# A change to a kernel

A Trainium2 kernel in Tile. Each change is traced through the code before it is run; then its result is given, and at the end why.

## The inputs

From the reference program:

~~~python
D_MODEL = 1024
BATCH = 1
SEQ = 1024
DEPTH = 2
A_HEADS = 4
A_DK = 64
A_DV = 128
B_HEADS = 4
B_DK = 128
B_DV = 128
B_CONV = 5
C_WIDTH = 512
C_CONV = 31
D_HEADS = 8
D_DH = 64
D_GROUPS = ((128, 1), (512, 4), (2048, 16))
REL_BUCKETS = 32
REL_MAX_DIST = 1024
CHUNK = 64
EPS = 1e-6
NEG = -1e30
MIX_EVEN = A_HEADS * A_DV + B_HEADS * B_DV
MIX_ODD = C_WIDTH + D_HEADS * D_DH
B_QKV = B_HEADS * (2 * B_DK + B_DV)
EVEN_SPLITS = (A_HEADS * A_DK, A_HEADS * A_DK, A_HEADS * A_DV, A_HEADS * A_DV, 4 * A_HEADS, B_QKV, 4 * B_HEADS, MIX_EVEN)
ODD_SPLITS = (C_WIDTH, C_WIDTH, D_HEADS * D_DH, D_HEADS * D_DH, D_HEADS * D_DH, MIX_ODD)
EVEN_IN = sum(EVEN_SPLITS)
ODD_IN = sum(ODD_SPLITS)
N_EVEN = (DEPTH + 1) // 2
N_ODD = DEPTH // 2
kernel_name = 'bidir_hybrid_mlstm_gdn_conformer_dilated'
_drawn_inputs = setup_inputs
def setup_inputs(seed: int = 0) -> dict:
    key = jax.random.key(seed)
    ks = jax.random.split(key, 24)
    f32 = jnp.float32
    def nrm(k, shape, sd):
        return jax.random.normal(k, shape, f32) * sd
    forget_b = jnp.linspace(3.0, 6.0, A_HEADS, dtype=f32)
    m_gate_b = jnp.concatenate([nrm(ks[6], (N_EVEN, 2, A_HEADS), 0.1), forget_b + nrm(ks[7], (N_EVEN, 2, A_HEADS), 0.1)], axis=1)
    dt = jnp.exp(jax.random.uniform(ks[8], (N_EVEN, 2, B_HEADS), f32, math.log(1e-3), math.log(1e-1)))
    dt_bias = dt + jnp.log(-jnp.expm1(-dt))
    a_log = jnp.log(jax.random.uniform(ks[9], (N_EVEN, 2, B_HEADS), f32, 1.0, 16.0))
    return {
        'x': nrm(ks[0], (BATCH, SEQ, D_MODEL), 1.0),
        'c': nrm(ks[1], (BATCH, D_MODEL), 1.0),
        'norm_g': 1.0 + nrm(ks[2], (DEPTH, D_MODEL), 0.02),
        'ada_w': nrm(ks[3], (DEPTH, D_MODEL, 3 * D_MODEL), D_MODEL ** -0.5),
        'ada_b': nrm(ks[4], (DEPTH, 3 * D_MODEL), 0.02),
        'ev_w_in': nrm(ks[5], (N_EVEN, D_MODEL, EVEN_IN), D_MODEL ** -0.5),
        'ev_m_gate_b': m_gate_b,
        'ev_dn_dt_bias': dt_bias,
        'ev_dn_a_log': a_log,
        'ev_dn_conv_w': nrm(ks[10], (N_EVEN, B_CONV, B_QKV), B_CONV ** -0.5),
        'ev_m_norm_g': 1.0 + nrm(ks[11], (N_EVEN, A_HEADS * A_DV), 0.02),
        'ev_dn_norm_g': 1.0 + nrm(ks[12], (N_EVEN, B_HEADS * B_DV), 0.02),
        'ev_w_out': nrm(ks[13], (N_EVEN, MIX_EVEN, D_MODEL), MIX_EVEN ** -0.5),
        'od_w_in': nrm(ks[14], (N_ODD, D_MODEL, ODD_IN), D_MODEL ** -0.5),
        'od_dw_w': nrm(ks[15], (N_ODD, C_CONV, C_WIDTH), C_CONV ** -0.5),
        'od_dw_b': nrm(ks[16], (N_ODD, C_WIDTH), 0.02),
        'od_ln_g': 1.0 + nrm(ks[17], (N_ODD, C_WIDTH), 0.02),
        'od_ln_b': nrm(ks[18], (N_ODD, C_WIDTH), 0.02),
        'od_w_out': nrm(ks[19], (N_ODD, MIX_ODD, D_MODEL), MIX_ODD ** -0.5),
        'rel_bias': nrm(ks[20], (REL_BUCKETS, D_HEADS), 0.5),
        'final_g': 1.0 + nrm(ks[21], (D_MODEL,), 0.02),
    }
def setup_inputs(seed=0):
    import zlib
    import numpy as np
    out = dict(_drawn_inputs(seed))
    spreads = {}
    factors = {'norm_g': 3.313,
     'ev_m_norm_g': 8.0,
     'ev_dn_norm_g': 8.0,
     'od_dw_b': 8.0,
     'od_ln_g': 8.0,
     'od_ln_b': 8.0,
     'final_g': 2.746}
    for name, (base, spread) in spreads.items():
        noise = np.random.default_rng([zlib.crc32(name.encode()), seed]).standard_normal(out[name].shape)
        drawn = base * np.exp(spread * noise) if base else spread * noise
        out[name] = jnp.asarray(drawn.astype(out[name].dtype))
    for name, factor in factors.items():
        out[name] = (out[name] * factor).astype(out[name].dtype)
    return out
~~~

## The kernel

This version passes the check below. Parts that the changes do not touch are left out, as marked.

~~~python
from contextlib import ExitStack
import numpy as np
import concourse.bass as bass
import concourse.tile as tile
from concourse import mybir
from concourse.masks import make_identity
from concourse._compat import with_exitstack
F32 = mybir.dt.float32
F32R = mybir.dt.float32r
AF = mybir.ActivationFunctionType
ALU = mybir.AluOpType
AX = mybir.AxisListType
PSUM = bass.MemoryType.PSUM
DRAM = bass.MemoryType.DRAM
P = 128
T = 1024
D = 1024
KT = 8
NCH = 8
# ... lines 20 to 43 left out
def trunk(ctx, tc, x, c, norm_g, ada_w, ada_b, ev_w_in, ev_m_gate_b, ev_dn_dt_bias, ev_dn_a_log,
# ... lines 45 to 47 left out
    def pool(name, bufs, space=None):
# ... lines 49 to 55 left out
    psb = pool("psb", 1, PSUM)
    U = pool("pu", 1).tile([P, 8448], F32, name="U")
    def part_of(t_, off, shape):
        n = 1
        for k in shape:
            n *= k
        ap = t_[:, off:off + n]
        if len(shape) == 2:
            return ap.rearrange("p (a b) -> p a b", b=shape[1])
        if len(shape) == 3:
            return ap.rearrange("p (a b c) -> p a b c", b=shape[1], c=shape[2])
        return ap
    def sl(off, *shape):
        return part_of(U, off, shape)
    def ring(off, n, *shape, of=None):
        size = 1
        for k in shape:
            size *= k
        i = 0
        while True:
            yield part_of(U if of is None else of, off + (i % n) * size, shape)
            i += 1
# ... lines 78 to 85 stand in the diff
        return ap.bitcast(F32)
    def low():
        return tc.high_priority(-100000)
    def behind(ins, first):
        tc.add_manual_dep(ins, first.name, mybir.DependencyInfo(mybir.DependencyClass.NoSync, mybir.DependencyReason.DATA),
# ... lines 91 to 94 left out
    def nm(s):
        uid[0] += 1
        return f"{s}_{uid[0]}"
    def htile(name):
        return wk.tile([P, 512], F32, tag="h", name=nm(name), bufs=3)
    def half(hf):
        return slice(hf * 512, hf * 512 + 512)
    def mm(o, l, r, s, e, shared=False):
        return nc.tensor.matmul(o, lhsT=l, rhs=r, start=s, stop=e, skip_group_check=shared).ins
# ... lines 104 to 107 left out
    diag4 = cst.tile([P, P], F32, name="diag4")
    nc.vector.memset(diag4, 0.0)
    for g in range(4):
        nc.vector.memset(diag4[32 * g:32 * g + 32, 32 * g:32 * g + 32], 1.0)
# ... lines 112 to 116 left out
    def tr(o, i):
        k = i.shape[0]
        nc.tensor.transpose(o, i, ident[:k, :k])
# ... lines 120 to 133 left out
    def load_ada(c0, tag):
        r = []
        for k2 in range(2):
            shape = [P, 4, 256]
            t_ = page(nm("ada"), shape, tag=tag) if tag else next(ada_r)
# ... lines 139 to 142 left out
    b_ = bank("vecps")
    tr(b_[:, 0:P], vst)
# ... lines 145 to 153 left out
    def ada_sum(tiles, name):
        acc = next(acc_r)
        for k in range(KT):
            w_ = tiles[k // 4][:, k % 4, :]
            if k == 0:
                nc.vector.tensor_scalar(out=acc, in0=w_, scalar1=cs[:, 0:1], scalar2=None, op0=ALU.mult)
# ... lines 160 to 167 stand in the diff
        nc.vector.tensor_tensor(out=modc[l][:, b0:b0 + n], in0=ps[:, 0:n], in1=vec[:, C_AB + 24 * l + b0:C_AB + 24 * l + b0 + n], op=ALU.add)
    def fold(l, k0, n):
        nc.vector.scalar_tensor_tensor(out=gs[l][:, k0:k0 + n], in0=modc[l][:, 8 + k0:8 + k0 + n], scalar=1.0,
                                       in1=vec[:, C_NG + 8 * l + k0:C_NG + 8 * l + k0 + n], op0=ALU.add, op1=ALU.mult)
    def token_rms(xt, junk):
        ss = wk.tile([P, 1], F32, tag="ss", name=nm("ss"), bufs=4)
        r = wk.tile([P, 1], F32, tag="rr", name=nm("rr"), bufs=4)
# ... lines 175 to 178 left out
    def to_hT(l, xns, ks, hT):
        hhi, hlo = hT
        for k in ks:
            ps = bank(nm("hps"), tag="B")
            for i, xn in enumerate(xns):
                tr(ps[:, i * P:(i + 1) * P], xn[:, k * P:(k + 1) * P])
            h = htile("h")
# ... lines 186 to 194 left out
    def wsplit(w_ap, name, own=False):
# ... lines 196 to 206 left out
        nc.scalar.copy(out=hi, in_=raw)
# ... lines 208 to 215 left out
    def project(w, hT, name, use):
        for hf in range(2):
            ps = ibank(nm(name))
# ... lines 219 to 223 left out
    ada = [[]]
    for i in range(2):
        load_x(2 * i)
        load_x(2 * i + 1)
        ada[0].append(load_ada(1024 * i, "h"))
    wgr = sl(6656, KT, 32)
# ... lines 230 to 241 left out
            nc.vector.tensor_scalar(out=xts[ti], in0=xts[ti], scalar1=r, scalar2=None, op0=ALU.mult)
    for ti in range(4):
# ... lines 244 to 250 stand in the diff
                          in_=wgr.rearrange("p k (g c) -> p k g c", g=4))
    nc.scalar.copy(out=wghi, in_=zg)
    nc.gpsimd.tensor_tensor(out=wglo, in0=zg, in1=f(wghi), op=ALU.subtract)
    group = [(wghi, wglo)]
    for h in range(2):
        group.append(wsplit(w0[:, 2064 + h * P:2064 + h * P + P], "dk", h == 1))
        if h == 0:
            ada.append([load_ada(c0 + 256, "h") for c0 in (0, 1024)])
    for ti in range(4, 8):
        load_x(ti)
    for g in range(2, 4):
        ada.append([load_ada(c0 + 256 * g, "k" if g == 3 and c0 else None) for c0 in (0, 1024)])
    cwst = sl(7040, P)
# ... lines 264 to 275 left out
    gps = [[], []]
    def first(g, hf):
# ... lines 278 to 284 stand in the diff
    columns(1)
    first(1, 0)
    for ti in range(4, 8):
        scale_x(ti)
    first(0, 1)
    first(1, 1)
    columns(2)
    first(2, 0)
    columns(3)
    first(2, 1)
    first(3, 0)
    first(3, 1)
    cw = cst.tile([P, 60], F32, name="cw")
    b_ = bank("cwps", tag="B")
    tr(b_[:, 0:P], cwst)
# ... lines 300 to 312 left out
    ssq = cst.tile([P, NCH, 4], F32, name="ssq")
    ivr = cst.tile([P, NCH, 4], F32, name="ivr")
    def conv_in():
        xp = page(nm("xp"), (P, T + 4))
# ... lines 317 to 319 left out
    def conv5(xp, cidx, y):
        w_ = lambda j: cw[:, j * 12 + cidx:j * 12 + cidx + 1]
        nc.vector.tensor_scalar(out=y, in0=xp[:, 0:T], scalar1=w_(0), scalar2=None, op0=ALU.mult)
        for j in range(1, 5):
            nc.vector.scalar_tensor_tensor(out=y, in0=xp[:, j:j + T], scalar=w_(j), in1=y, op0=ALU.mult, op1=ALU.add)
        nc.scalar.activation(out=xp[:, 0:T], in_=y, func=AF.Tanh, scale=0.5)
        nc.vector.scalar_tensor_tensor(out=y, in0=xp[:, 0:T], scalar=1.0, in1=y, op0=ALU.add, op1=ALU.mult)
    def conv5s(xp, cidx, y):
        for hf in range(2):
# ... lines 329 to 336 left out
    def squares(b_, ss, q, h):
        junk = wk.tile([P, P], F32, tag="junk", name=nm("junk"))
        for i in range(4):
            nc.scalar.activation(out=junk, in_=b_[:, i * P:(i + 1) * P], func=AF.Square,
                                 accum_out=ss[:, q * 4 + i, h:h + 1])
    def turn(src, q, tag="t"):
        b_ = bank(nm("turn"), tag=tag)
        for i in range(4):
            tr(b_[:, i * P:(i + 1) * P], src[:, (q * 4 + i) * P:(q * 4 + i + 1) * P])
        return b_
# ... lines 347 to 349 left out
    def dn_k(h, xp):
        conv5(xp, 4 + h, kT[h])
        for q in range(2):
            b_ = turn(kT[h], q)
            squares(b_, ssk, q, h)
            t_ = htile("kt")
            nc.scalar.copy(out=t_, in_=b_)
            put_t(kt_d, t_, q, h)
    mac_r = ring(7424, 2, 512)
    g_row = dr.tile([2, D], F32, name="g_row")
    def modulation():
        for l, c0 in ((0, 2048), (0, 2560), (1, 0), (1, 1024), (1, 512), (1, 1536), (1, 2048), (1, 2560)):
            acc = sl(6912, 512)
            for k in range(KT):
                t_ = next(mac_r)
                ld = nc.sync.dma_start(out=t_, in_=ada_w[l, k * P:(k + 1) * P, c0:c0 + 512])
                behind(ld.ins, pace["load"])
                nc.scalar.mul(out=t_ if k else acc, in_=t_, mul=cs[:, k:k + 1])
                if k:
                    nc.gpsimd.tensor_tensor(out=acc, in0=acc, in1=t_, op=ALU.add)
# ... lines 370 to 372 left out
                yield
            with tc.issue_after(pace["mm"]):
# ... lines 375 to 381 stand in the diff
                    nc.vector.tensor_tensor(out=b_, in0=ps[0:1], in1=b_, op=ALU.add)
                    nc.sync.dma_start(out=g_row[l:l + 1, c0 - 2048:c0 - 1536], in_=b_)
        pace["done"] = True
    pace["gen"] = modulation()
    row_r = ring(0, 6, T)
    def rtile(name):
        return next(row_r)
    Pg = rtile("Pg")
    for hf in range(2):
        nc.scalar.activation(out=Pg[:, half(hf)], in_=gps[hf][0], func=AF.Identity, scale=gv[:, 1:2], bias=gv[:, 5:6])
    xps = []
    for h in range(2):
        xp, use = conv_in()
        for hf in range(2):
            use(hf, gps[hf][1 + h])
        xps.append(xp)
    for h in range(2):
        dn_k(h, xps[h])
    for h in range(2, 4):
        xp, use = conv_in()
        in0(2064 + h * P, "dk", use)
        dn_k(h, xp)
# ... lines 404 to 412 left out
        for r_, pos in zip(rst, (0, P - 1)):
# ... lines 414 to 509 left out
    def brow(src, d, ch):
        return src[4 * d:4 * d + 4, ch * P:(ch + 1) * P].rearrange("(o h) l -> o h l", o=1).to_broadcast([P, 4, P])
# ... lines 512 to 514 left out
    def dn_scales():
        nc.vector.tensor_scalar(out=ssk, in0=ssk, scalar1=4.0 * EPS, scalar2=None, op0=ALU.add)
        fl = lambda t_: t_.rearrange("p a b -> p (a b)")
        powh(fl(ivr), fl(ssk), 32, pos=True)
        nc.vector.tensor_scalar(out=ivr, in0=ivr, scalar1=0.5, scalar2=None, op0=ALU.mult)
        rec = cst.tile([P, NCH, 4], F32, name="rec")
        nc.vector.reciprocal(out=rec, in_=ssk)
        for d in range(2):
            nc.vector.tensor_tensor(out=cc[:, :, 4 * d:4 * d + 4], in0=bcol[:, :, 4 * d:4 * d + 4], in1=rec, op=ALU.mult)
        nc.vector.tensor_scalar(out=ncc, in0=cc, scalar1=-1.0, scalar2=None, op0=ALU.mult)
        nc.vector.tensor_tensor(out=ckef, in0=cc, in1=kef, op=ALU.mult)
    def decays(B_, d, ch):
        sel_mask(B_, d)
        for h in range(4):
            nc.scalar.activation(out=B_[:, h, :], in_=B_[:, h, :], func=AF.Exp, bias=ngc[:, ch, 4 * d + h:4 * d + h + 1])
# ... lines 530 to 532 left out
    def etile(tag):
        return wk.tile([P, 4, P], F32, tag=tag, name=nm("E"), bufs=2)
# ... lines 535 to 541 stand in the diff
        nc.sync.dma_start(out=B_, in_=gc_d[:, tcs].rearrange("(o r) l -> o r l", o=1).to_broadcast([P, 8, P]))
        for d in range(2):
            decays(B_[:, 4 * d:4 * d + 4, :], d, ch)
            for h in range(4):
                u = 4 * d + h
# ... lines 547 to 553 stand in the diff
        nc.scalar.copy(out=Nt, in_=ps)
        nc.sync.dma_start(out=nt_d[ch].rearrange("h i j -> i h j"), in_=Nt)
    def dn_inverse(n):
        NL = sl(0, 4160)
        iv_r = ring(4160, 2, 512)
        def iv(shape):
            n = 1
            for k in shape:
                n *= k
            return part_of(next(iv_r)[:, 0:n], 0, shape)
        sq = NL[:, 0:4096].rearrange("p (a b) -> p a b", b=64)
        for d, src in enumerate((nd_d[0], nt_d)):
            for b in range(2):
                bs = slice(64 * b, 64 * b + 64)
# ... lines 568 to 570 left out
        for k in range(30, 0, -1):
            m = 31 - k
            t_ = iv([2, k, m])
            nc.vector.tensor_tensor(out=t_, in0=D2[:, :, 0:k, k:k + 1].to_broadcast([P, 2, k, m]),
                                    in1=D2[:, :, k:k + 1, k + 1:32].to_broadcast([P, 2, k, m]), op=ALU.mult)
            nc.vector.tensor_tensor(out=D2[:, :, 0:k, k + 1:32], in0=D2[:, :, 0:k, k + 1:32], in1=t_, op=ALU.add)
# ... lines 577 to 584 stand in the diff
        lanes4 = [(d, b, slice(64 * d + 32 * b, 64 * d + 32 * b + 32)) for d in range(2) for b in range(2)]
        Z, AT, B = [sl(1024 * i, 32, 32) for i in range(3)]
        for t_, src, j, i in ((Z, xl_d[0], 0, 1), (AT, xl_d[1], 0, 0), (B, xl_d[0], 1, 1)):
# ... lines 588 to 632 stand in the diff
            put_t(vt_d, t_, q, h)
    gcol = cst.tile([P, 8], F32, name="gcol")
# ... lines 635 to 657 left out
        for hf in range(2):
# ... lines 659 to 677 left out
    def mlstm_weights(ch):
        tcs = slice(ch * P, ch * P + P)
        qk = next(qk_r)
        nc.sync.dma_start(out=qk, in_=mqk_d[:, :, tcs].rearrange("a p t -> p a t"))
        Ss = [bank(nm("S"), (P, 2, P), "B") for e in range(2)]
        for q in range(2):
            for e in range(2):
                hp = slice(e * 64, e * 64 + 64)
                mm(Ss[e][:, q, :], qk[hp, 2 + q, :], qk[hp, q, :], True, True)
        for d in range(2):
            E = etile("Em")
            nc.sync.dma_start(out=E, in_=brow(nmu_d, d, ch))
            sel_mask(E, d)
            for h in range(4):
                nc.scalar.activation(out=E[:, h, :], in_=E[:, h, :], func=AF.Exp, bias=acol[:, ch, 4 * d + h:4 * d + h + 1])
            for e in range(2):
                nc.vector.tensor_tensor(out=E[:, e::2, :], in0=Ss[e], in1=E[:, e::2, :], op=ALU.mult)
            nc.sync.dma_start(out=es_d[d, ch], in_=E)
    mmarks = {}
    def mlstm_step(j):
# ... lines 698 to 704 stand in the diff
                nc.sync.dma_start(out=qt, in_=qt_d[d, :, :, tcs].rearrange("q p t -> p q t"))
            v_ = next(mv_r)
            nc.sync.dma_start(out=v_[:, :, 0:P], in_=mv_d[tcs])
            den = wk.tile([P, 2, 2], F32, tag="den", name=nm("den"))
            pss = [bank(nm("num"), (P, 2, P + 1), "B") for e in range(2)]
            for q in range(2):
                for e in range(2):
                    pace["cps"] = mm(pss[e][:, q, :], E[:, 2 * q + e, :], v_[:, 2 * q + e, :],
                                     q == 0 or j == 0, j == 0, q > 0 and j > 0)
            if j > 0:
                for q in (1, 0):
                    for e in range(2):
                        hp = slice(e * 64, e * 64 + 64)
                        pace["cps"] = mm(pss[e][:, q, :], qt[hp, q, :], mC[d][hp, q, :], False, q == 0, q > 0)
            for e in range(2):
                nc.vector.tensor_tensor(out=den[:, e, :], in0=pss[e][:, :, P], in1=flo[:, ch, 4 * d + e:4 * d + 4:2], op=ALU.max)
# ... lines 721 to 727 stand in the diff
            for h in range(4):
                o_ = om[:, h, :]
# ... lines 730 to 735 left out
            nc.sync.dma_start(out=oml_d[ch], in_=om)
            seen1.add(ch)
# ... lines 738 to 744 stand in the diff
                    mC[d] = sl(6144 + 258 * d, 2, P + 1)
                for q in range(2):
# ... lines 747 to 751 left out
    def m_q(j):
        mq = page(nm("mq"), tag="a")
        in0(j * P, "mq", lambda hf, ps: nc.scalar.copy(out=mq[:, half(hf)], in_=ps))
        nc.sync.dma_start(out=mqk_d[j], in_=mq)
        for d in range(2):
            wb = page(nm("wb"), tag="a")
            for e in range(2):
                r_ = 4 * d + 2 * j + e
                nc.sync.dma_start(out=wb[e * 64:e * 64 + 64], in_=wrow_d[r_:r_ + 1].to_broadcast([64, T]))
# ... lines 761 to 763 left out
    def m_k(j):
        mk = page(nm("mk"))
# ... lines 766 to 772 stand in the diff
                nc.vector.tensor_tensor(out=t_.rearrange("p (c h d) -> p c h d", h=2, d=64),
                                        in0=b_.rearrange("p (c h d) -> p c h d", h=2, d=64),
                                        in1=kwf[:, q * 4:q * 4 + 4, h0:h0 + 2].rearrange("p c (h o) -> p c h o", o=1).to_broadcast([P, 4, 2, 64]),
                                        op=ALU.mult)
                nc.sync.dma_start(out=kw_d[d, q * 512:q * 512 + 512, 2 * j:2 * j + 2, :].rearrange("(c p) h d -> p c h d", p=P),
                                  in_=t_.rearrange("p (c h d) -> p c h d", h=2, d=64))
    def m_v(h):
# ... lines 780 to 786 stand in the diff
    VISITS = [0, 7, 1, 6, 2, 5, 3, 4]
    def mlstm(j):
        for ch in VISITS[0:4] if j == 0 else VISITS[2 * j + 2:2 * j + 4]:
            mlstm_weights(ch)
        mlstm_step(j)
    def dn_lanes(n):
        dn_scales()
# ... lines 794 to 808 stand in the diff
    def dn_step(j):
        for d in range(2):
            ch = j if d == 0 else NCH - 1 - j
            tcs = slice(ch * P, ch * P + P)
            u8 = slice(4 * d, 4 * d + 4)
            fb, sb = slice(64 * d, 64 * d + 64), slice(64 - 64 * d, 128 - 64 * d)
            Y = next(Y_r)
            nc.gpsimd.memset(Y[sb, :, fb], 0.0)
            for b in range(2):
                bs = slice(b * 64, b * 64 + 64)
                nc.sync.dma_start(out=Y[bs, :, bs], in_=xl_d[d][d, b, ch].rearrange("h j i -> j h i"))
            aux = next(aux_r)
            nc.sync.dma_start(out=aux[fb, 0], in_=xl_d[1 - d][d, d, ch].rearrange("h j i -> j h i"))
            nc.sync.dma_start(out=aux[fb, 1], in_=nd_d[d, ch, :, fb, sb].rearrange("h j i -> j h i"))
            ps = bank(nm("T1"), (P, 4, 64), "t")
            for h in range(4):
                mm(ps[sb, h, :], aux[fb, 1, h, :], aux[fb, 0, h, :], True, True)
            nc.scalar.copy(out=aux[sb, 0], in_=ps[sb])
            ps = bank(nm("T2"), (P, 4, 64), "t")
            for h in range(4):
                mm(ps[fb, h, :], aux[sb, 0, h, :], Y[sb, h, sb], True, True)
            nc.scalar.copy(out=Y[fb, :, sb], in_=ps[fb])
# ... lines 831 to 837 stand in the diff
                for h in range(4):
# ... lines 839 to 845 stand in the diff
                B_ = Bs[d]
                nc.sync.dma_start(out=at_d[1 - d, ch], in_=Bs[1 - d])
            vv = next(vv_r)
            nc.sync.dma_start(out=vv, in_=vt_d[tcs])
            if j > 0:
                ps = bank(nm("kS"), (P, 4, P), "A")
                for h in range(4):
                    mm(ps[:, h, :], kT[h][:, tcs], Sst[d][:, h, :], True, True)
# ... lines 854 to 856 left out
            ps = bank(nm("Yr"), (P, 4, P), "A")
            for h in range(4):
                mm(ps[:, h, :], Y[:, h, :], vv[:, h, :], True, True)
            for h in range(4):
                nc.scalar.mul(out=vv[:, h, :], in_=ps[:, h, :], mul=cc[:, ch, 4 * d + h:4 * d + h + 1])
            bc4 = lambda t_: t_[:, ch, u8].rearrange("p (h o) -> p h o", o=1).to_broadcast([P, 4, P])
            if j < NCH - 1:
                ke = next(ke_r)
                nc.sync.dma_start(out=ke, in_=kt_d[tcs])
                v2 = next(v2_r)
# ... lines 867 to 873 stand in the diff
                    pe_ = posE[:, ch, 4 * d + h:4 * d + h + 1]
                    if ch in seen2:
                        nc.vector.scalar_tensor_tensor(out=o_[:, h, :], in0=pq[:, h, :], scalar=pe_, in1=o_[:, h, :],
                                                       op0=ALU.mult, op1=ALU.add)
                    else:
                        nc.scalar.mul(out=o_[:, h, :], in_=pq[:, h, :], mul=pe_)
            if j < NCH - 1:
                pS = bank(nm("dS"), (P, 4, P), "A")
# ... lines 882 to 895 stand in the diff
                nc.vector.tensor_tensor(out=o_, in0=ps, in1=o_, op=ALU.add)
            else:
                nc.scalar.copy(out=o_, in_=ps)
            seen2.add(ch)
        return last
    def load_wout(w, gate, tags="h" * 16):
        his, los = [], []
        for k in range(KT):
            raw = wk.tile([P, D], F32, tag="wraw", name=nm("woraw"))
            nc.sync.dma_start(out=raw, in_=w[k * P:(k + 1) * P, :])
            for i, g_ in enumerate(gate):
# ... lines 907 to 910 left out
            nc.scalar.copy(out=hi, in_=raw)
# ... lines 912 to 915 left out
    def mix_split(m, n):
        hi = wk.tile([P, KT, P], F32R, tag="whi", name=nm("mhi"))
        lo = wk.tile([P, KT, P], F32R, tag="wlo", name=nm("mlo"))
        nc.scalar.copy(out=hi[:, 0:n], in_=m)
        nc.vector.tensor_tensor(out=lo[:, 0:n], in0=m, in1=f(hi[:, 0:n]), op=ALU.subtract)
        return [(hi[:, k, :], lo[:, k, :]) for k in range(n)]
    def out_tile(parts, wo, use):
        his, los = wo
        for hf in range(2):
            ps = ibank(nm("y"))
            s_ = half(hf)
            for k, (hi, lo) in enumerate(parts):
                mm(ps, hi, his[k][:, s_], k == 0, False)
                mm(ps, hi, los[k][:, s_], False, False)
                mm(ps, lo, his[k][:, s_], False, k == KT - 1)
# ... lines 931 to 933 left out
    nc.vector.tensor_scalar(out=ssq, in0=ssq, scalar1=4.0 * EPS, scalar2=128.0, op0=ALU.add, op1=ALU.mult)
    nc.vector.reciprocal(out=rq2, in_=ssq)
    powh(rqs.rearrange("p a b -> p (a b)"), ssq.rearrange("p a b -> p (a b)"), 32)
# ... lines 937 to 943 stand in the diff
            nc.scalar.activation(out=junk, in_=src[h // 4][:, h % 4, :], func=AF.Square, scale=128.0 ** -0.5,
                                 accum_out=ss[:, 0, h:h + 1])
# ... lines 946 to 949 left out
        g_ = page(nm("g"), (P, 8, P))
# ... lines 951 to 960 stand in the diff
        return g_
# ... lines 962 to 965 left out
    xo_r = ring(0, 6, D)
    def out0(ti, pool_, after):
        if pool_ is None:
            xt = page(nm("x"))
        else:
            xt = next(xo_r)
# ... lines 972 to 977 left out
        for t in after:
# ... lines 979 to 981 left out
        r = token_rms(xt, m_.rearrange("p a b -> p (a b)") if pool_ is None else sl(6144, D))
# ... lines 983 to 987 left out
    def half1(hf):
        r = []
        for ti in range(4 * hf, 4 * hf + 4):
            if ti not in kept:
                xt = next(xo_r)
# ... lines 993 to 998 left out
    for step, n in ((dn_step, 0), (m_k, 0), (m_k, 1), (gate_chunk, 0), (dn_step, 1), (mlstm, 0), (gate_chunk, 1), (dn_step, 2),
                    (gate_chunk, 2), (mlstm, 1), (dn_step, 3), (gate_chunk, 3), (mlstm, 2), (gate_chunk, 4), (gate_chunk, 5),
# ... lines 1001 to 1017 stand in the diff
        out0(ti, U, after)
    hT1[0] = alloc_hT(1, ("a", "k"))
    half1(0)
    for ti, after in ((5, (7,)), (6, ()), (7, ())):
        out0(ti, U, after)
# ... lines 1023 to 1028 left out
    nc.sync.dma_start(out=sn[0:8], in_=seen.to_broadcast([8, N1 + N23]))
    rb = sl(7168, 8)[0:32]
    nc.sync.dma_start(out=rb, in_=rel_bias)
    for a0, n in ((0, N1), (N1, N23)):
        b_ = bank(nm("rbps"))
        mm(b_[0:8, 0:n], rb, oh[0:32, a0:a0 + n], True, True)
# ... lines 1035 to 1039 left out
    for g, (a0, n) in enumerate(((0, N1), (N1, N23))):
# ... lines 1041 to 1050 left out
    b_ = bank("cw1ps")
# ... lines 1052 to 1059 left out
    def glu(cidx):
        u_ = page(nm("gbt"))
        xp = page(nm("xp31"), tag="h")
        wb, wa = [wsplit(w1[:, c0 + cidx * P:c0 + cidx * P + P], "g") for c0 in (512, 0)]
        for hf in range(2):
# ... lines 1065 to 1076 left out
    def conv31s(cidx, xp):
        y = us[cidx]
        for t0 in (0, 512):
            for d, w_ in taps(cidx):
                lo, hi = max(t0, -d), min(t0 + 512, T - d)
                if d == 0:
                    nc.scalar.activation(out=y[:, lo:hi], in_=xp[:, lo:hi], func=AF.Identity, scale=w_,
                                         bias=vec[:, C_DWB + cidx:C_DWB + cidx + 1])
                else:
                    t_ = htile("cv")[:, 0:hi - lo]
                    nc.scalar.mul(out=t_, in_=xp[:, lo + d:hi + d], mul=w_)
                    nc.gpsimd.tensor_tensor(out=y[:, lo:hi], in0=y[:, lo:hi], in1=t_, op=ALU.add)
    def conv31(cidx, xp):
        y = us[cidx]
        for d, w_ in taps(cidx):
            lo, hi = max(0, -d), min(T, T - d)
            if d == 0:
                nc.vector.tensor_scalar(out=y, in0=xp, scalar1=w_, scalar2=vec[:, C_DWB + cidx:C_DWB + cidx + 1],
                                        op0=ALU.mult, op1=ALU.add)
            else:
                nc.vector.scalar_tensor_tensor(out=y[:, lo:hi], in0=xp[:, lo + d:hi + d], scalar=w_, in1=y[:, lo:hi],
                                               op0=ALU.mult, op1=ALU.add)
    def layer_norm():
        sms = []
        for hf in range(2):
            s_ = half(hf)
            sm = htile("sm")
# ... lines 1104 to 1106 left out
            sms.append(sm)
# ... lines 1108 to 1114 stand in the diff
        for hf in range(2):
            s_ = half(hf)
            sq = [htile("sq") for i in range(2)]
            for i in range(4):
                nc.scalar.activation(out=sq[min(i, 1)], in_=us[i][:, s_], func=AF.Square)
# ... lines 1120 to 1126 stand in the diff
            nc.scalar.activation(out=rs, in_=rs, func=AF.Exp, scale=-0.5)
            for i in range(4):
                u_ = us[i][:, s_]
                nc.vector.tensor_tensor(out=u_, in0=u_, in1=rs, op=ALU.mult)
                th = htile("th")
# ... lines 1132 to 1138 left out
    def qkv(p_):
# ... lines 1140 to 1143 left out
        own = [slice(64 * e, 64 * e + 64) for e in range(2)]
        def use_q(hf, ps):
            s_ = half(hf)
            for e in range(2):
                hp, op = own[e], own[1 - e]
# ... lines 1149 to 1163 left out
        b_ = ibank(nm("vps"), (P, 4, P))
        tr(b_[0:64, 0, :], vT_[:, 0:64])
        tr(b_[0:64, 1, :], vT_[:, 960:1024])
        nc.scalar.copy(out=v1[0:64, 0:9:8, :], in_=b_[0:64, 0:2, :])
        for j0, n in ((1, 4), (5, 3)):
            b_ = ibank(nm("vps"), (P, 4, P))
            for j in range(n):
                o_ = 64 + (j0 + j - 1) * P
                tr(b_[:, j, :], vT_[:, o_:o_ + P])
            nc.scalar.copy(out=v1[:, j0:j0 + n, :], in_=b_[:, 0:n, :])
        for q in range(2):
            b_ = ibank(nm("vps"), (P, 4, P))
            for j in range(4):
                i = q * 4 + j
                tr(b_[:, j, :], r4(vT_)[:, i // 2, (i % 2) * P:(i % 2) * P + P])
            nc.scalar.copy(out=v2[:, q * 4:q * 4 + 4, :], in_=b_)
        return Q, K, KL, v1, v2
    def attention(p_, t_in):
        Q, K, KL, v1, v2 = t_in
        bias = sl(4608, 2, 640)
        for e in range(2):
            for g, (b0, n) in enumerate(((0, 256), (256, 384))):
                nc.sync.dma_start(out=bias[:, e, b0:b0 + n],
                                  in_=z_d[g, 2 * p_ + e, 0:P * 512].rearrange("(q l) -> q l", l=512)[:, 127:127 + n])
# ... lines 1188 to 1194 stand in the diff
            pss = [bank(nm("sc"), tag="A") for e in range(2)]
            for e in range(2):
                mm(pss[e][:, c0:c1], Q[e][:, q1], K[e][:, k1], True, False)
                mm(pss[e][:, 256:512], r4(Q[e])[:, i // 2, q2], r4(K[e])[:, i // 2, :], False, False, True)
            for e in range(2):
                hp = slice(64 * e, 64 * e + 64)
                mm(pss[e][:, 256:512], r4(Q[e])[hp, i // 2, q2], r4(KL)[hp, i // 2, :], False, False, True)
                mm(pss[e][:, c0:c1], Q[e][hp, q1], KL[hp, k1], False, True)
            for e in range(2):
                hp = slice(64 * e, 64 * e + 64)
                ps = pss[e]
                pt = wk.tile([P, 512], F32, tag=("E", "Em")[e], name=nm("pt"), bufs=2)
                PT = next(PT_r)
                mn1, mn2 = o2[:, 0, 130 + e:131 + e], o2[:, 1, 130 + e:131 + e]
                x1_, x2_ = pt[:, c0:c1], pt[:, 256:512]
                g0_ = 256 + (1 - hb) * P
# ... lines 1211 to 1216 left out
                tb = bank(nm("pT"), (P, 4, P), "B")
# ... lines 1218 to 1332 left out
    def load_acc(ti, pool_=None):
# ... lines 1334 to 1339 left out
    def add_out(ti, ms, k0, bank_=ibank):
        his, los = wo
        for hf in range(2):
# ... lines 1343 to 1353 left out
    for ti in range(EARLY):
# ... lines 1355 to 1358 left out
    for hf in range(2):
        s_ = half(hf)
        nc.vector.tensor_tensor(out=m7[:, s_], in0=m7[:, s_], in1=oT[:, s_], op=ALU.mult)
        nc.scalar.copy(out=m7hi[:, s_], in_=m7[:, s_])
        nc.vector.tensor_tensor(out=m7lo[:, s_], in0=m7[:, s_], in1=f(m7hi[:, s_]), op=ALU.subtract)
    for ti in range(EARLY):
# ... lines 1365 to 1378 left out
        b_ = next(pf)
        for hf in range(2):
# ... lines 1381 to 1387 left out
        for hf in range(2):
            nc.sync.dma_start(out=out[0, rows1(ti), half(hf)], in_=b_[:, half(hf)])
    for late, early in zip(range(EARLY, 8), ((0,), (1, 2), (3,), ())):
        load_acc(late, pf)
        add_out(late, load_mix(late) + last(late), 0)
        for ti in early:
# ... lines 1394 to 1412 left out
    for i, (shape, dtype) in enumerate(_OUTS):
# ... lines 1414 to 1419 left out
~~~

## The check

Each version is built for the chip and then run in the instruction-level simulator with its race detector on. The run must end, and the outputs must be finite and agree with the reference within bounds. A version can fail by a data race, a semaphore race, a deadlock, NaN or inf, wrong values, a read of memory that it has not written, or a refusal by the build. The simulator fills memory that was never written with NaN and refuses most reads of bytes that still belong to an earlier tile. Tile gives a tile its slot at its first write; tiles of one tag take their slots in the order in which the code first writes them, while other ready work may be reordered; a deadlock over slots is found when the kernel is built. The race detector takes semaphore waits and drains, with what follows from them, as order. Queue order serves between TensorE's matmuls and transposes, except in the row-tile case below; on another engine it does not order a compute instruction's write after an earlier compute instruction's read, whatever the distance. It also counts as data races, when nothing orders them, two engines on one PSUM bank and 32-partition quadrant, reads included; two matmuls from different row tiles of one tiling mode into one bank and quadrant; and two Pool instructions in which different Q7 cores both read or both write the same 16 partitions, the cores being counted from each operand's start partition. A wait on an engine's compute instruction covers its earlier compute instructions. Most reads of SBUF or PSUM bytes last written under another tensor's name are refused, padding included.

## Change 1, to the kernel above

~~~diff
--- before.py
+++ after.py
@@ -78,8 +78,9 @@
     PAGES = {"h": 16, "a": 8, "k": 4, "b": 3}
     def page(name, shape=(P, T), dt=F32, tag="b"):
         return pg.tile(list(shape), dt, tag=tag, name=name, bufs=PAGES[tag])
+    BANKS = {"t": 1, "A": 2, "B": 2, "C": 1}
     def bank(name, shape=(P, 512), tag="t"):
-        return psb.tile(list(shape), F32, tag=tag, name=name, bufs=2)
+        return psb.tile(list(shape), F32, tag=tag, name=name, bufs=BANKS[tag])
     def ibank(name, shape=(P, 512)):
         return psi.tile(list(shape), F32, tag="in", name=name)
     def f(ap):
@@ -160,8 +161,8 @@
             else:
                 nc.vector.scalar_tensor_tensor(out=acc, in0=w_, scalar=cs[:, k:k + 1], in1=acc, op0=ALU.mult, op1=ALU.add)
         return acc
-    def ada_cols(l, acc, b0):
-        ps = bank(nm("adaps"), tag="B")
+    def ada_cols(l, acc, b0, tag="t"):
+        ps = bank(nm("adaps"), tag=tag)
         n = acc.shape[1] // P
         for b in range(n):
             mm(ps[:, b:b + 1], acc[:, b * P:(b + 1) * P], one, True, True)
@@ -244,7 +245,7 @@
         scale_x(ti)
     def columns(g):
         for tiles, b0 in zip(ada[g], (2 * g, 8 + 2 * g)):
-            ada_cols(0, ada_sum(tiles, "ada"), b0)
+            ada_cols(0, ada_sum(tiles, "ada"), b0, "B")
         fold(0, 2 * g, 2)
     columns(0)
     nc.vector.tensor_copy(out=zg.rearrange("p k (g c) -> p k g c", g=4)[:, :, :, 0:8],
@@ -278,7 +279,7 @@
         ks = range(2 * g, 2 * g + 2)
         to_hT(0, xts[hf * 4:hf * 4 + 4], ks, hT[hf])
         if g == 0:
-            gps[hf] = [ibank(nm("first")) if hf == 0 and i < 2 else bank(nm("first"), tag="tAA"[i] if hf else "t") for i in range(len(group))]
+            gps[hf] = [ibank(nm("first")) if hf == 0 and i < 2 else bank(nm("first"), tag="CAA"[i] if hf else "t") for i in range(len(group))]
         for w_, ps in zip(group, gps[hf]):
             prod(ps, w_, hT[hf], ks)
     first(0, 0)
@@ -375,7 +376,7 @@
                 if c0 < 2048:
                     ada_cols(l, acc, c0 // P)
                 else:
-                    ps = bank(nm("gps"), tag="B")
+                    ps = bank(nm("gps"))
                     mm(ps[0:1], one, acc, True, True)
                     b_ = htile("grow")[0:1]
                     nc.sync.dma_start(out=b_, in_=ada_b[l:l + 1, c0:c0 + 512])
@@ -535,7 +536,7 @@
     n_r, nt_r = ring(0, 4, 8, P), ring(4096, 2, 4, P)
     def dn_system(ch):
         tcs = slice(ch * P, ch * P + P)
-        KK = bank(nm("KK"), (P, 4, P), "B")
+        KK = bank(nm("KK"), (P, 4, P), "A")
         for h in range(4):
             mm(KK[:, h, :], kT[h][:, tcs], kT[h][:, tcs], True, True)
         B_ = next(n_r)
@@ -547,7 +548,7 @@
                 nc.vector.scalar_tensor_tensor(out=B_[:, u, :], in0=KK[:, h, :], scalar=ncc[:, ch, u:u + 1],
                                                in1=B_[:, u, :], op0=ALU.mult, op1=ALU.mult)
             nc.sync.dma_start(out=nd_d[d, ch].rearrange("h j i -> j h i"), in_=B_[:, 4 * d:4 * d + 4, :])
-        ps = bank(nm("NT"), (P, 4, P), "A")
+        ps = bank(nm("NT"), (P, 4, P), "C")
         for h in range(4):
             tr(ps[:, h, :], B_[:, 4 + h, :])
         Nt = next(nt_r)
@@ -577,8 +578,9 @@
         nc.vector.memset(NL[:, 0:4096:65], 1.0)
         lane = lambda t_: t_.rearrange("d b c h j i -> (d b c h) (j i)")
         nc.sync.dma_start(out=lane(xl_d[0]), in_=NL[:, 0:4096])
+        tr_r = ring(4160, 3, 8, 64)
         for q in range(8):
-            r_ = iv([8, 64])
+            r_ = next(tr_r)
             nc.scalar.copy(out=r_, in_=sq[:, :, q * 8:q * 8 + 8].rearrange("p a b -> p b a"))
             nc.sync.dma_start(out=lane(xl_d[1])[:, q * 512:(q + 1) * 512], in_=r_.rearrange("p a b -> p (a b)"))
         part = lambda t_, d, b, j, i: t_[d, b].rearrange("c h j i -> j (c h) i")[32 * j:32 * j + 32, :, 32 * i:32 * i + 32]
@@ -588,45 +590,49 @@
             for d, b, g_ in lanes4:
                 nc.sync.dma_start(out=t_[g_], in_=part(src, d, b, j, i))
         VT = sl(3072, 4, 8, 32)
-        zd_r = ring(4096, 4, 4, 4, 32)
-        own = diag4.rearrange("p (o g i) -> p o g i", o=1, g=4).to_broadcast([P, 4, 4, 32])
-        spread = lambda ap: ap.rearrange("p u (o i) -> p u o i", o=1).to_broadcast([P, 4, 4, 32])
-        for ch in range(NCH):
-            u4 = slice(4 * ch, 4 * ch + 4)
-            ZD, GD = next(zd_r), next(zd_r)
-            nc.vector.tensor_tensor(out=ZD, in0=spread(Z[:, u4, :]), in1=own, op=ALU.mult)
-            ps = bank(nm("iG"), (P, 4, 32), "B")
-            for h in range(4):
-                mm(ps[:, h, :], ZD[:, h].rearrange("p g i -> p (g i)"), AT[:, 4 * ch + h, :], True, True)
+        ZD, GD = sl(4096, 8, 4, 32), sl(5120, 8, 4, 32)
+        own = diag4.rearrange("p (o g i) -> p o g i", o=1, g=4).to_broadcast([P, 8, 4, 32])
+        spread = lambda ap: ap.rearrange("p u (o i) -> p u o i", o=1).to_broadcast([P, 8, 4, 32])
+        def first_product(r):
+            nc.vector.tensor_tensor(out=ZD, in0=spread(Z[:, 8 * r:8 * r + 8, :]), in1=own, op=ALU.mult)
+            ps = bank(nm("iG"), (P, 8, 32), "A")
+            for u in range(8):
+                mm(ps[:, u, :], ZD[:, u].rearrange("p g i -> p (g i)"), AT[:, 8 * r + u, :], True, True)
+            return ps
+        ps = first_product(0)
+        for r in range(4):
             nc.vector.tensor_tensor(out=GD, in0=spread(ps), in1=own, op=ALU.mult)
-            ps = bank(nm("iV"), (P, 4, 32), "A")
-            for h in range(4):
-                mm(ps[:, h, :], GD[:, h].rearrange("p g i -> p (g i)"), B[:, 4 * ch + h, :], True, True)
-            nc.scalar.copy(out=Z[:, u4, :], in_=ps)
-            ps = bank(nm("iT"), (P, 4, 32), "t")
-            tr(ps.rearrange("p g j -> p (g j)"), Z[:, u4, :].rearrange("p h i -> p (h i)"))
-            nc.scalar.copy(out=VT[:, :, ch, :], in_=ps)
+            if r < 3:
+                ps = first_product(r + 1)
+            pv = bank(nm("iV"), (P, 8, 32), "C")
+            for u in range(8):
+                mm(pv[:, u, :], GD[:, u].rearrange("p g i -> p (g i)"), B[:, 8 * r + u, :], True, True)
+            nc.scalar.copy(out=Z[:, 8 * r:8 * r + 8, :], in_=pv)
+            pt_ = bank(nm("iT"), (P, 2, 4, 32), "C")
+            for c_ in range(2):
+                tr(pt_[:, c_].rearrange("p g j -> p (g j)"), Z[:, 8 * r + 4 * c_:8 * r + 4 * c_ + 4, :].rearrange("p h i -> p (h i)"))
+            nc.scalar.copy(out=VT[:, :, 2 * r:2 * r + 2, :], in_=pt_.rearrange("p c g j -> p g c j"))
         for d, b, g_ in lanes4:
             nc.sync.dma_start(out=part(xl_d[0], d, b, 0, 1), in_=Z[g_])
         for h in range(4):
             nc.sync.dma_start(out=xl_d[1][:, :, :, h, 32:64, 0:32].rearrange("d b c i j -> i (d b c) j"),
                               in_=VT[32 * h:32 * h + 32].rearrange("p g c j -> p (g c) j"))
     qT_d = dr.tile([4, P, T], F32, name="qT_d")
-    def dn_q(h, tags="tB"):
+    def dn_q(h):
         xp, use = conv_in()
         in0(1552 + h * P, "dq", use)
         y = page(nm("qT"))
         (conv5s if h in (3,) else conv5)(xp, h, y)
         nc.sync.dma_start(out=qT_d[h], in_=y)
         for q in range(2):
-            squares(turn(y, q, tags[q]), ssq, q, h)
+            squares(turn(y, q), ssq, q, h)
     def dn_v(h):
         xp, use = conv_in()
         in0(2576 + h * P, "dv", use)
         y = page(nm("vT"))
         (conv5s if h in (2,) else conv5)(xp, 8 + h, y)
         for q in range(2):
-            b_ = turn(y, q, "tt"[q])
+            b_ = turn(y, q)
             t_ = htile("vt")
             nc.vector.tensor_tensor(out=t_.rearrange("p (c d) -> p c d", d=P), in0=b_.rearrange("p (c d) -> p c d", d=P),
                                     in1=ivr[:, q * 4:q * 4 + 4, h:h + 1].to_broadcast([P, 4, P]), op=ALU.mult)
@@ -698,7 +704,7 @@
         for d in range(2):
             ch = j if d == 0 else NCH - 1 - j
             tcs = slice(ch * P, ch * P + P)
-            E = etile("E")
+            E = etile("Em")
             nc.sync.dma_start(out=E, in_=es_d[d, ch])
             if j > 0:
                 qt = next(qt_r)
@@ -721,7 +727,7 @@
                 nc.vector.scalar_tensor_tensor(out=den[:, e, :], in0=pss[e][:, :, P], scalar=-1.0, in1=den[:, e, :],
                                                op0=ALU.mult, op1=ALU.max)
             nc.vector.reciprocal(out=den, in_=den)
-            om = etile("Em")
+            om = next(om_r)
             if ch in seen1:
                 nc.sync.dma_start(out=om, in_=oml_d[ch])
             mmarks[j] = pace["cps"]
@@ -738,7 +744,7 @@
             if j < NCH - 1:
                 kw = next(kw_r)
                 nc.sync.dma_start(out=kw, in_=kw_d[d, tcs])
-                ps = bank(nm("Cps"), (P, 2, P + 1), "t")
+                ps = bank(nm("Cps"), (P, 2, P + 1), "B")
                 for h in range(4):
                     mm(ps[(h % 2) * 64:(h % 2) * 64 + 64, h // 2, :], kw[:, h, :], v_[:, h, :], True, True)
                 if j == 0:
@@ -766,7 +772,7 @@
         in0(256 + j * P, "mk", lambda hf, ps: nc.scalar.mul(out=mk[:, half(hf)], in_=ps, mul=0.125))
         nc.sync.dma_start(out=mqk_d[2 + j], in_=mk)
         for q in range(2):
-            b_ = turn(mk, q, "tB"[q])
+            b_ = turn(mk, q)
             for d in range(2):
                 t_ = htile("kw")
                 h0 = 4 * d + 2 * j
@@ -780,7 +786,7 @@
         vT = page(nm("vT"), tag="a")
         in0(512 + h * P, "mv", lambda hf, ps: nc.scalar.copy(out=vT[:, half(hf)], in_=ps))
         for q in range(2):
-            b_ = turn(vT, q, "tB"[q])
+            b_ = turn(vT, q)
             t_ = htile("mv")
             nc.scalar.copy(out=t_, in_=b_)
             put_t(mv_d, t_, q, h)
@@ -794,15 +800,16 @@
         for ch in range(NCH):
             dn_system(ch)
         dn_inverse(0)
-    for step, n in ((m_v, 0), (m_v, 1), (dn_lanes, 0), (dn_q, 0), (dn_v, 0), (m_v, 2), (dn_q, 1), (m_q, 0), (dn_v, 1), (m_v, 3),
-                    (dn_q, 2), (m_q, 1), (dn_v, 2), (dn_q, 3), (dn_v, 3)):
+    for step, n in ((m_v, 0), (m_v, 1), (dn_q, 0), (dn_v, 0), (dn_lanes, 0), (m_v, 2), (m_v, 3), (m_q, 0), (m_q, 1),
+                    (dn_q, 1), (dn_v, 1), (dn_q, 2), (dn_v, 2), (dn_q, 3), (dn_v, 3)):
         step(n)
     qt_pg, mv_pg, qk_pg, dq_pg = [page(n_, (P, 1032), tag="a") for n_ in ("qtkw", "mvc", "qkc", "dqc")]
     qt_r, kw_r, qk_r = ring(0, 2, 2, P, of=qt_pg), ring(512, 2, 4, 64, of=qt_pg), ring(0, 2, 4, P, of=qk_pg)
     mv_r, dq_r = ring(0, 2, 4, P + 1, of=mv_pg), ring(0, 2, 4, P, of=dq_pg)
     nc.gpsimd.memset(part_of(mv_pg, 0, (8, P + 1))[:, :, P:P + 1], 1.0)
     Sst = [None, None]
-    Y_r, aux_r, vv_r, ke_r, v2_r = [ring(1024 * i, 2, *sh) for i, sh in enumerate(((4, P), (2, 4, 64), (4, P), (4, P), (4, P)))]
+    Y_r, ke_r, v2_r, vv_r = [ring(1024 * i, 2, 4, P) for i in range(4)]
+    aux_r, om_r = ring(5120, 2, 2, 4, 64), ring(6660, 1, 4, P)
     ogd = [page(f"ogd{q}", (P, 2, 4, P), tag="a") for q in range(4)]
     at_d = dr.tile([2, NCH, P, 4, P], F32, name="at_d")
     seen2 = set()
@@ -831,7 +838,7 @@
             qc = next(dq_r)
             nc.sync.dma_start(out=qc, in_=qT_d[:, :, tcs].rearrange("h p t -> p h t"))
             if ch in seen2:
-                B_ = etile(("E", "Em")[d])
+                B_ = etile("E")
                 nc.sync.dma_start(out=B_, in_=at_d[d, ch])
             else:
                 ps = bank(nm("KQ"), (P, 4, P), "t")
@@ -839,7 +846,7 @@
                     mm(ps[:, h, :], kT[h][:, tcs], qc[:, h, :], True, True)
                 Bs = {}
                 for d_ in (d, 1 - d):
-                    B_ = Bs[d_] = etile(("E", "Em")[d_])
+                    B_ = Bs[d_] = etile("E")
                     nc.sync.dma_start(out=B_, in_=brow(gc_d, d_, ch))
                     decays(B_, d_, ch)
                     nc.vector.tensor_tensor(out=B_, in0=B_, in1=ps, op=ALU.mult)
@@ -867,7 +874,7 @@
                 nc.vector.tensor_tensor(out=v2, in0=ps, in1=bc4(ckef), op=ALU.mult)
             o_ = ogd[ch // 2][:, ch % 2]
             if j > 0:
-                pq = bank(nm("qS"), (P, 4, P), "t")
+                pq = bank(nm("qS"), (P, 4, P), "C")
                 for h in range(4):
                     mm(pq[:, h, :], qc[:, h, :], Sst[d][:, h, :], True, True)
                 for h in range(4):
@@ -882,14 +889,14 @@
                 for h in range(4):
                     mm(pS[:, h, :], ke[:, h, :], v2[:, h, :], True, True)
                 if j == 0:
-                    Sst[d] = sl(5120 + 512 * d, 4, P)
+                    Sst[d] = sl(4096 + 512 * d, 4, P)
                     nc.vector.tensor_copy(out=Sst[d], in_=pS)
                 else:
                     for h in range(4):
                         nc.vector.scalar_tensor_tensor(out=Sst[d][:, h, :], in0=Sst[d][:, h, :],
                                                        scalar=eglb[:, 4 * d + h, ch:ch + 1], in1=pS[:, h, :],
                                                        op0=ALU.mult, op1=ALU.add)
-            ps = bank(nm("o"), (P, 4, P), "t")
+            ps = bank(nm("o"), (P, 4, P), "C")
             for h in range(4):
                 last = mm(ps[:, h, :], B_[:, h, :], vv[:, h, :], True, True)
             if j > 0:
@@ -937,7 +944,7 @@
     def mix0(ti, early=False):
         ss = wk.tile([P, 2, 8], F32, tag="hss", name=nm("hss"))
         junk = wk.tile([P, P], F32, tag="junk", name=nm("junk"))
-        om = htile("om").rearrange("p (h d) -> p h d", h=4) if early else etile("E")
+        om = htile("om").rearrange("p (h d) -> p h d", h=4)
         nc.sync.dma_start(out=om, in_=oml_d[ti])
         src = [om, ogd[ti // 2][:, ti % 2]]
         for h in range(8):
@@ -951,10 +958,10 @@
         nc.sync.dma_start(out=g_, in_=mix_d[:, :, ti * P:(ti + 1) * P].rearrange("c p t -> p c t"))
         for i in range(2):
             i4 = slice(4 * i, 4 * i + 4)
-            n_ = etile("Em")
+            n_ = htile("n").rearrange("p (h d) -> p h d", h=4)
             nc.gpsimd.tensor_tensor(out=n_, in0=src[i],
                                     in1=ss[:, 1, i4].rearrange("p (h o) -> p h o", o=1).to_broadcast([P, 4, P]), op=ALU.mult)
-            b_ = bank(nm("nT"), (P, 4, P), "A")
+            b_ = bank(nm("nT"), (P, 4, P), "t")
             for h in range(4):
                 tr(b_[:, h, :], n_[:, h, :])
             nc.vector.tensor_tensor(out=g_[:, i4, :], in0=b_, in1=g_[:, i4, :], op=ALU.mult)
@@ -1001,17 +1008,19 @@
                     (dn_step, 4), (mlstm, 3)):
         step(n)
     half_done = gate_pair(6)
-    for step, n in ((mlstm, 4), (dn_step, 5), (mlstm, 5), (dn_step, 6), (mlstm, 6), (dn_step, 7), (mlstm, 7)):
-        step(n)
     assert next(pace["gen"], None) is None and pace.get("done")
+    mlstm(4)
     with tc.issue_after(half_done):
         g0 = [sl(7424 + 512 * i, 512) for i in range(2)]
         for i in range(2):
             nc.sync.dma_start(out=g0[i], in_=g_row[0:1, half(i)].to_broadcast([P, 512]))
         mixed.append(mix0(3, True))
         wo = load_wout(ev_w_out[0], g0)
-        for ti, after in ((3, (4,)), (4, (2,)), (2, (1,))):
+    for j, ti, after in ((5, 3, (4,)), (6, 4, (2,)), (7, 2, (1,))):
+        dn_step(j)
+        with tc.issue_after(half_done):
             out0(ti, None, after)
+        mlstm(j)
     fold(1, 0, 8)
     hT1 = [None, None]
     for ti, after in ((1, (0, 5)), (0, (6,))):
@@ -1108,7 +1117,7 @@
         yield
         for hf in range(2):
             s_ = half(hf)
-            b_ = bank(nm("mean"), tag="t")
+            b_ = bank(nm("mean"), tag="C")
             mm(b_, ones, sms[hf], True, True)
             for i in range(4):
                 nc.vector.tensor_tensor(out=us[i][:, s_], in0=us[i][:, s_], in1=b_, op=ALU.subtract)
@@ -1120,7 +1129,7 @@
                 if i:
                     nc.gpsimd.tensor_tensor(out=sq[0], in0=sq[0], in1=sq[1], op=ALU.add)
             yield
-            v_ = bank(nm("var"), tag="t")
+            v_ = bank(nm("var"), tag="C")
             mm(v_, ones, sq[0], True, True)
             rs = htile("rstd")
             nc.scalar.activation(out=rs, in_=v_, func=AF.Ln, bias=epsc)
@@ -1188,7 +1197,7 @@
         for i in range(8):
             c0, c1 = (64, 256) if i == 0 else (0, 192) if i == 7 else (0, 256)
             hb = i % 2
-            ob = bank(nm("ob"), (P, 2, 2, 64), "t")
+            ob = bank(nm("ob"), (P, 2, 2, 64), "tC"[hb])
             o2 = wk.tile([P, 2, 132], F32, tag="o2", name=nm("o2"))
             q1, k1 = slice(i * P, i * P + P), slice(i * P - 64 + c0, i * P - 64 + c1)
             q2 = slice(hb * P, hb * P + P)
~~~

### Trace

1. Hunks in order.
- `bank`: slots t 1, A 2, B 2, C 1.
- `ada_cols` gains `tag` (default t); `columns` passes B.
- `gps[1]`: tAA becomes CAA.
- `modulation` gate bank: B to t.
- `dn_system`: KK to A, NT to C.
- `dn_inverse`: ring `tr_r` at 4160; four rounds of 8 units, ZD 4096, GD 5120; iG A, iV and iT C.
- `dn_q`, `dn_v`: `turn` on t.
- `mlstm_step`: E on Em, `om` from `om_r`, Cps on B.
- `m_k`, `m_v`: `turn` on t.
- Step list: `dn_q` 0 and `dn_v` 0 now precede `dn_lanes`.
- U rings moved; `om_r` at 6660.
- `dn_step`: both `B_` on E; qS and o on C; `Sst` at 4096.
- `mix0`: `om`, `n_` from `htile`; nT on t.
- Tail: assert earlier; `out0` between `dn_step(j)` and `mlstm(j)`.
- `layer_norm`: mean, var on C; attention `ob` alternates t, C.

2. PSUM space. Before: t, A, B at 2 each, 6 banks. After: 1+2+2+1 = 6. The largest new shapes, (8, 32) and (2, 4, 32), hold 256 fp32, and the Trainium skill (PSUM — Partial Sum Buffer) puts a bank at 512. The total is unchanged.

3. Can two t tiles be live at once? `gps[0]` is [in, in, t] and `gps[1]` is [C, A, A]. While they are held, `to_hT`, `columns` and `cwps` draw on B. The t tile is read by `use(0, gps[0][2])` before `dn_k` calls `turn`. Each `turn` result is read (`squares`, copy, multiply) before the next. In `dn_step`, T1 is released by `nc.scalar.copy(out=aux[sb, 0], ...)`, T2 by the copy into Y, KQ by the two multiplies into `B_`. Lines 404 to 509 and `gate_chunk` are left out. In the printed code one slot suffices.

4. `dn_inverse` by hand. r=0: ZD from Z units 0..7, iG in an A slot; GD reads it; `first_product(1)` rewrites ZD after the eight matmuls that read it, which Tile orders on U; iV in C, copied to Z 0..7; iT takes C after that copy, which it also needs as data. r=2 touches units 16..23, prefetching 24..31. r=3 skips the prefetch and writes VT chunks 6, 7. Chunk index 2r+c_ matches units 4·ch..4·ch+3. Ranges: VT 3072..4095, ZD 4096..5119, GD 5120..6143, disjoint; `tr_r` spans 4160..5695, clear of `sq` 0..4095. `spread(ps)` is the single PSUM input of a VectorE instruction, and `own` is in SBUF. The arithmetic equals the old loop.

5. The moved read in the step list. `dn_v` multiplies with `in1=ivr[:, q * 4:q * 4 + 4, h:h + 1]`. Who writes `ivr` first? It is declared by `ivr = cst.tile([P, NCH, 4], F32, name="ivr")`. The printed writers are `powh(fl(ivr), fl(ssk), 32, pos=True)` and the following `tensor_scalar`, both in `dn_scales`. The printed caller is the first line of `dn_lanes`: `dn_scales()`. Old order: m_v 0, m_v 1, dn_lanes, dn_q 0, dn_v 0; the write preceded every read. New order: m_v 0, m_v 1, dn_q 0, dn_v 0, dn_lanes. So `dn_v(0)` reads `ivr[:, 0:4, 0]` at q=0 and `ivr[:, 4:8, 0]` at q=1 before `dn_scales` is traced. Dependencies follow trace order, so the later `powh` write is placed behind these reads, not ahead. No schedule delivers the scale to head 0. The product goes through `put_t(vt_d, t_, q, h)` and is loaded into `vv` in every `dn_step`. `dn_v` 1 to 3 follow `dn_lanes` and are sound. `dn_q(0)` writes only `ssq` and `qT_d`, and `dn_scales` uses `ssk`, complete since `dn_k`. Finding: a read of bytes never written under `ivr`.

6. U layout in the scan phase. Y 0..1023, ke 1024..2047, v2 2048..3071, vv 3072..4095, `Sst` 4096..5119, aux 5120..6143, `mC` 6144..6659: disjoint. `om_r` covers 6660..7171. `modulation` keeps `acc = sl(6912, 512)`, 6912..7423. They share 6912..7171, columns 0..259 of `acc`. At each printed `yield`, `acc` holds a sum not yet read by its matmul. If the generator is still open during `mlstm` 0 to 3, `om` replaces those columns and the modulation comes out finite but wrong. The lines that advance `pace["gen"]` are left out; the assert only bounds the end at `gate_pair(6)`. This stays a possible later fault.

7. `mlstm_step` slots. Both `pss` fill B; Cps needs one back. The `den` reads and the `om` loop precede Cps in the code; lines 730 to 735 are left out. For d=1 the two `pss` take the slot already freed and the one Cps frees after the `mC` update. Em serves `mlstm_weights` (each E stored by DMA) and then one E per direction. The single `om` slot is rewritten only after `nc.sync.dma_start(out=oml_d[ch], in_=om)`, a write-after-read that Tile tracks. No cycle forms here.

8. `dn_step` slots. j=0, d=0: both E slots are taken; one leaves through the DMA to `at_d`, the other after the o matmuls, which need nothing from d=1. For j≥4 one E tile per direction. qS is read into `o_` before o claims C. `at_d` indexing is untouched, so the data path stands.

9. Tail order. `mix0(3)` follows `dn_step(4)` and `mlstm(4)`, which finish chunks 3 and 4. j=5: after=(4,), complete. j=6: after=(2,), finished by `dn_step(5)` and `mlstm(5)`. j=7: after=(1,), finished by step 6 of both. `mix0` holds `om` plus two `n_` tiles: 3 of the 3 `htile` slots. The GpSimd multiply reads SBUF only. `g0` at 7424 follows the assert as it did. Each chunk is ready when read.

10. `layer_norm`: mean(0) is released by four subtracts before mean(1); var follows. `ob` for i=0, 1, 7 uses t, C, C, two banks in alternation as before. The rest of `attention` is left out; the printed part shows no PSUM tile held across a `yield`.

11. Weighing. Step 5 holds on every schedule and comes first in program order; the overlap of step 6 depends on unseen pacing and would show only in the final comparison. The forecast is failure at `dn_v(0)`, reading `ivr` before anything has written it; a NaN report downstream or a build complaint about the unwritten tile are the less likely forms.

Verdict before the run: it reads memory that it has not written, or goes out of bounds (chance of passing: 3 in 100).

### Result

The version read memory that it had not written, or went out of bounds.

~~~text
RuntimeError: Attempt to read data for sbuf tensor ivr_664 (id: 101) accessed memory that's uninitialized
~~~

## Trying a fix

Step 5 found it: `ivr_664` is the `ivr` that `dn_v(0)` reads before `dn_scales`. A repair can trace that call before the step loop, which keeps the new order. Step 6's `om_r` also loses its overlap with `acc`: `om` moves to `htile`.

~~~diff
--- before.py
+++ after.py
@@ -728,5 +728,5 @@
                                                op0=ALU.mult, op1=ALU.max)
             nc.vector.reciprocal(out=den, in_=den)
-            om = next(om_r)
+            om = htile("om").rearrange("p (h d) -> p h d", h=4)
             if ch in seen1:
                 nc.sync.dma_start(out=om, in_=oml_d[ch])
@@ -797,8 +797,8 @@
         mlstm_step(j)
     def dn_lanes(n):
-        dn_scales()
         for ch in range(NCH):
             dn_system(ch)
         dn_inverse(0)
+    dn_scales()
     for step, n in ((m_v, 0), (m_v, 1), (dn_q, 0), (dn_v, 0), (dn_lanes, 0), (m_v, 2), (m_v, 3), (m_q, 0), (m_q, 1),
                     (dn_q, 1), (dn_v, 1), (dn_q, 2), (dn_v, 2), (dn_q, 3), (dn_v, 3)):
@@ -810,5 +810,5 @@
     Sst = [None, None]
     Y_r, ke_r, v2_r, vv_r = [ring(1024 * i, 2, 4, P) for i in range(4)]
-    aux_r, om_r = ring(5120, 2, 2, 4, 64), ring(6660, 1, 4, P)
+    aux_r = ring(5120, 2, 2, 4, 64)
     ogd = [page(f"ogd{q}", (P, 2, 4, P), tag="a") for q in range(4)]
     at_d = dr.tile([2, NCH, P, 4, P], F32, name="at_d")
~~~

`ivr` is now written before `dn_v(0)` is traced, and `ssk` is complete after `dn_k`; `bcol` and `kef` are likely complete too. `om` adds a user to the three `h` slots but no space, and no other printed `h` tile is first written before its store. The remaining risks are slot cycles in the single t and C banks or in left-out lines, and a second fault hidden so far. A pass is more likely than not. Chance of passing: 70 in 100.

The patched version passed the check.

The pass confirms that tracing `dn_scales()` before the step loop cures the uninitialized read, without a chip run. The new step order stays. The readiness of `bcol` and `kef` was a guess at left-out lines. The patch gives up the `om_r` ring and puts `om` into the three `h` slots; no run tested that hunk alone, so its need is not proven. Moving `(dn_v, 0)` behind `(dn_lanes, 0)` is another place to mend, at the cost of part of the reordering.

## Why change 1 failed

The deciding rule is Tile's: dependencies follow traced order, so a read traced before the first write gets no producer to wait for. Before the change, `(dn_lanes, 0)` stood third in the step list, ahead of every `dn_v`, and that protected the read. A chip would be harmed too (not run): head 0 of `vt_d` would be scaled by whatever bytes lay in the tile.

The trace in hindsight. Step 5 decided it, with the right cause.

The result settles the form left open in step 11: the build accepted the kernel and the read itself was refused, before any NaN. It does not settle the overlap of `om_r` with `acc` in step 6, since the run stopped earlier; the patched version does not keep that overlap, so whether it harms is not run.

Steps 3, 6, 7, 9 and 10 rested partly on left-out lines (`gate_chunk`, the pacing of `pace["gen"]`, the `om` loop, `out0`, the rest of `attention`).

To carry over. When a change reorders a list of steps, list the tiles each step reads and find the step that first writes them, including writes made by a helper called inside another step; the writer must still come earlier in traced order.
